# A change to a kernel

A Trainium2 kernel in Tile. Each change is traced through the code before it is run; then its result is given, and at the end why.

## The inputs

From the reference program:

~~~python
D_MODEL = 1024
BATCH = 1
SEQ = 1024
DEPTH = 1
N_BRANCH = 4
MIX_W = D_MODEL // 2
RW_N = 64
RW_H = MIX_W // RW_N
RW_RANK_W = 64
RW_RANK_A = 64
RW_RANK_G = 128
RW_GN_EPS = 64e-5
RW_COLS = 3 * MIX_W + RW_RANK_W + RW_RANK_A + RW_RANK_G
ML_H = 4
ML_DV = MIX_W // ML_H
ML_DK = ML_DV // 2
ML_CHUNK = 64
ML_COLS = 2 * ML_H * ML_DK + 2 * MIX_W + 4 * ML_H
LRU_BLOCKS = 8
LRU_BW = MIX_W // LRU_BLOCKS
LRU_CONV = 4
RG_C = 8.0
LRU_COLS = 2 * MIX_W
HG_D = 128
HG_H = MIX_W // HG_D
HG_CHUNK = 64
HG_COLS = 5 * MIX_W
D_FF = 2816
FFN_CONV = 3
NEG_BIG = -1e30
IN_SPLITS = (RW_COLS, ML_COLS, LRU_COLS, HG_COLS, N_BRANCH * D_MODEL)
N_IN = sum(IN_SPLITS)
kernel_name = "hybrid_rwkv7_mlstm_rglru_hgrn2_encoder"
_first_inputs = setup_inputs
_narrow_inputs = setup_inputs
~~~

The reference program's inputs, by name, type and shape:

~~~text
x: float32 [1, 1024, 1024]
c: float32 [1, 1024]
ada_w: float32 [1, 1024, 6144]
ada_b: float32 [1, 6144]
norm1_g: float32 [1, 1024]
w_in: float32 [1, 1024, 11024]
rw_mu: float32 [1, 1792]
rw_w0: float32 [1, 2, 512]
rw_w2: float32 [1, 2, 64, 512]
rw_a0: float32 [1, 2, 512]
rw_a2: float32 [1, 2, 64, 512]
rw_g2: float32 [1, 128, 512]
rw_kk: float32 [1, 512]
rw_ka: float32 [1, 512]
rw_rk: float32 [1, 8, 64]
rw_lnw: float32 [1, 512]
rw_lnb: float32 [1, 512]
ml_ibias: float32 [1, 2, 4]
ml_fbias: float32 [1, 2, 4]
ml_norm: float32 [1, 512]
lru_conv_w: float32 [1, 4, 512]
lru_conv_b: float32 [1, 512]
lru_wa: float32 [1, 2, 8, 64, 64]
lru_ba: float32 [1, 2, 512]
lru_wx: float32 [1, 2, 8, 64, 64]
lru_bx: float32 [1, 2, 512]
lru_lam: float32 [1, 2, 512]
hg_lb: float32 [1, 2, 512]
hg_norm: float32 [1, 512]
w_branch: float32 [1, 4, 512, 1024]
w_out: float32 [1, 1024, 1024]
norm2_g: float32 [1, 1024]
ffn_up: float32 [1, 1024, 5632]
ffn_conv_w: float32 [1, 3, 5632]
ffn_conv_b: float32 [1, 5632]
ffn_down: float32 [1, 2816, 1024]
final_g: float32 [1024]
~~~

## The kernel

This version passes the check below. Parts that the changes do not touch are left out, as marked.

~~~python
import math
from contextlib import ExitStack
from itertools import chain
import numpy as np
import concourse.bass as bass
import concourse.tile as tile
from concourse import mybir
from concourse.masks import make_identity
F32 = mybir.dt.float32
F32R = mybir.dt.float32r
U32 = mybir.dt.uint32
BF16 = mybir.dt.bfloat16
# ... lines 13 to 16 left out
P = 128
T = 1024
ADD, SUB, MUL, MAX, MIN = ALU.add, ALU.subtract, ALU.mult, ALU.max, ALU.min
class K:
# ... lines 21 to 25 left out
    def pool(self, name, bufs=1, space=None):
        if space is None:
            return self.ctx.enter_context(self.tc.tile_pool(name=name, bufs=bufs, reuse_waits="tile"))
        return self.ctx.enter_context(self.tc.tile_pool(name=name, bufs=bufs, space=space))
    def t(self, pool, shape, tag, dt=F32, **kw):
        self.n += 1
        return pool.tile(shape, dt, tag=tag, name=f"{tag}_{self.n}", **kw)
# ... lines 33 to 35 left out
    def ps(self, shape, tag=None):
        self.n += 1
        if tag is None:
            tag = self.PST[self.psturn % 2]
            self.psturn += 1
        return self.pp.tile(shape, F32, tag=tag, name=f"p{tag}_{self.n}", bufs=self.PSB[tag])
# ... lines 42 to 45 left out
        rows = self.t(wp, [P, P], f"rows{tagp}")
# ... lines 47 to 53 left out
        pt = self.ps([P, 512])
# ... lines 55 to 71 left out
        with self.tc.high_priority(offset=self.WP):
# ... lines 73 to 85 left out
    WB = {"raw": 3, "": 3, "raw_f": 1, "_f": 2}
# ... lines 87 to 102 left out
        nc.tensor.matmul(pt, lhsT=wh, rhs=uh, start=start, stop=False)
        nc.tensor.matmul(pt, lhsT=wh, rhs=ul, start=False, stop=False)
        nc.tensor.matmul(pt, lhsT=wl, rhs=uh, start=False, stop=stop)
# ... lines 106 to 110 left out
        pts = [self.ps([P, 512], tags[h]) for h in range(2)]
# ... lines 112 to 120 left out
        pt = self.ps([P, 512], self.htags[self.pturn % len(self.htags)])
# ... lines 122 to 130 left out
        src, pts, _ = pre
# ... lines 132 to 146 left out
        with self.tc.high_priority(offset=self.WP):
# ... lines 148 to 162 left out
    def split(self, src, hi, lo, hi_eng="v", lo_eng="p"):
# ... lines 164 to 182 left out
        nc.scalar.activation(e, e, AF.Exp, scale=-1.0)
        nc.scalar.activation(e, e, AF.Ln, bias=1.0)
# ... lines 185 to 293 left out
    def hg_unit(self, h, qs, fs, K2, v, o, wp):
        nc = self.nc
        NCK = T // P
# ... lines 297 to 311 left out
        def blocks(out, kt, qt):
            for c in range(NCK):
                for b in range(4):
                    t0 = c * P + 32 * b
                    mm = nc.tensor.matmul(out[32 * b:32 * b + 32, 32 * c:32 * c + 32], lhsT=kt(t0), rhs=qt(t0),
                                          start=True, stop=True, tile_position=(0, 32 * b))
            return mm
        pt = self.ps([P, 512])
# ... lines 320 to 322 left out
        for l in range(7):
            b = 1 << l
            nb = T // (2 * b)
            if l < 5:
# ... lines 327 to 333 left out
                mm = blocks(pt, lambda t: km[:, t:t + 32], lambda t: mix(Q2, t, 32, b))
                nc.vector.copy_predicated(a32, self.hgmask[:, l:l + 1, :].to_broadcast([P, NCK, 32]),
                                          pt.rearrange("p (c t) -> p c t", t=32))
            else:
                if l == 5:
                    offs = [self.ps([P, 4, P], "pc") for i in range(2)]
                for d in range(2):
                    for c in range(NCK):
                        for pr in range(P // (2 * b)):
                            base = 2 * b * pr
                            s0, t0 = (base, base + b) if d == 0 else (base + b, base)
                            mm = nc.tensor.matmul(offs[c // 4][s0:s0 + b, c % 4, t0:t0 + b],
# ... lines 346 to 350 left out
            Tn = []
            for d in range(2):
                fst, snd = (0, 1) if d == 0 else (1, 0)
# ... lines 354 to 375 left out
        for d in range(2):
# ... lines 377 to 382 left out
            st = self.t(wp, [P, NCK, P], f"hg_S{d}")
            order = list(range(NCK)) if d == 0 else list(range(NCK - 1, -1, -1))
# ... lines 385 to 406 left out
    def head_norm_T(self, o, y, wp, gcol, gate, tag, sqt="hn_sq"):
        nc = self.nc
        sq = self.t(wp, [P, 8, P], sqt)
        ss = self.t(wp, [P, 8], "hn_ss")
        nc.gpsimd.tensor_tensor(sq, o, o, op=MUL)
        nc.vector.tensor_reduce(ss, sq, axis=AX.X, op=ADD)
# ... lines 413 to 415 left out
        nc.vector.tensor_tensor(o, o, ss.unsqueeze(2).to_broadcast([P, 8, P]), op=MUL)
# ... lines 417 to 425 left out
    def ml_prep(self, ig, fg, wp, rp, dr):
        nc = self.nc
        NCK = T // P
        R = 64
# ... lines 430 to 432 left out
        nc.scalar.activation(e, e, AF.Exp, scale=-1.0)
        nc.scalar.activation(e, e, AF.Ln, bias=1.0)
# ... lines 435 to 438 left out
        gm = self.t(wp, [R, NCK], "ml_gm")
# ... lines 440 to 456 left out
        nc.vector.tensor_tensor(dec, gm, mp, op=ADD)
# ... lines 458 to 465 left out
        nc.vector.tensor_tensor(v3(w), v3(cB), gm.unsqueeze(2).to_broadcast([R, NCK, P]), op=ADD)
# ... lines 467 to 469 left out
        nc.scalar.activation(m, m, AF.Exp, scale=-1.0)
# ... lines 471 to 494 left out
    def ml_pair(self, p, qT, kT, v, hs, wp):
        nc = self.nc
        NCK = T // P
# ... lines 498 to 504 left out
        for d in range(2):
# ... lines 506 to 516 left out
            st = self.t(wp, [P, NCK, 129], f"ml_S{d}")
            order = list(range(NCK)) if d == 0 else list(range(NCK - 1, -1, -1))
            nc.gpsimd.memset(st[:, order[0], :], 0.0)
            for g in range(0, NCK - 1, 3):
                pt = self.ps([P, 512])
                cs = order[g:min(g + 3, NCK - 1)]
                for i, c in enumerate(cs):
                    for hh in range(2):
                        mm = nc.tensor.matmul(pt[64 * hh:64 * hh + 64, 129 * i:129 * i + 129],
# ... lines 526 to 533 left out
        for hh in range(2):
# ... lines 535 to 537 left out
            for d in range(2):
# ... lines 539 to 542 left out
                for c in range(NCK):
                    nc.scalar.activation(x[:, c, :], x[:, c, :], AF.Exp,
                                         bias=self.mlcol["cB"][:, c, 32 * d + h:32 * d + h + 1])
                D.append(x)
            for i in range(2):
                pt = self.ps([P, 4, P])
                for c4 in range(4):
                    sl = slice((4 * i + c4) * P, (4 * i + c4 + 1) * P)
                    mm = nc.tensor.matmul(pt[:, c4, :], lhsT=kT[r, sl], rhs=qT[r, sl], start=True, stop=True)
# ... lines 552 to 554 left out
            for d in range(2):
                num = self.t(wp, [P, NCK, 129], f"ml_num{d}")
                for g in range(0, NCK, 3):
                    n = min(3, NCK - g)
                    pt = self.ps([P, 512])
                    for i in range(n):
# ... lines 561 to 563 left out
                        mm = nc.tensor.matmul(o, lhsT=Qd[d][r, c * P:(c + 1) * P], rhs=St[d][r, c, :],
# ... lines 565 to 578 left out
    NB = 2
    def rw_params(self):
# ... lines 581 to 583 left out
        self.rw_b2 = self.t(self.cp, [P, 2, 8], "rw_b2")
        self.rw_omm = self.t(self.cp, [P, 14], "rw_omm")
        self.rw_hmu = self.t(self.cp, [P, 14], "rw_hmu")
        self.rw_sel = self.t(self.cp, [P, 4, 2], "rw_sel")
# ... lines 588 to 594 left out
        for h in range(2):
            hr = slice(64 * h, 64 * h + 64)
            nc.vector.tensor_scalar(self.rw_sel[hr, :, h], self.c("rw_rk", 0, 4)[hr], 0.5, None, op0=MUL)
    def rw_setup(self, wp):
# ... lines 599 to 604 left out
        for tl, nm in ((self.rw_mask, "k_rwm"), (self.rw_lm, "k_rwl"), (self.rw_half, "k_half")):
            nc.sync.dma_start(out=tl, in_=a[nm])
        W = P * self.NB
# ... lines 608 to 610 left out
        NC = 2 * self.NB
# ... lines 612 to 614 left out
        self.rw_turn = 0
        self.rw_M = {}
    def rw_proj(self, ct, x, wp, qb=2):
# ... lines 618 to 621 left out
        def evac(h, sl, pt):
            nc.scalar.activation(q[:, 1 + 512 * h:513 + 512 * h], pt, AF.Copy, scale=self.rw_hmu[:, ct:ct + 1])
            nc.scalar.activation(x[:, sl], pt, AF.Copy, scale=self.rw_omm[:, ct:ct + 1])
# ... lines 625 to 631 left out
    def rw_project(self, wp, extra):
        nc, a = self.nc, self.a
        NT = T // P
# ... lines 635 to 638 left out
        x = nc.scalar.activation(lor[0:64], lor[0:64], AF.Tanh)
# ... lines 640 to 642 left out
        for j in range(4):
# ... lines 644 to 652 left out
            for h in range(2):
                sl = slice(512 * h, 512 * h + 512)
# ... lines 655 to 658 left out
            for h in range(4):
                sl = slice(256 * h, 256 * h + 256)
# ... lines 661 to 672 left out
    def rw_v(self, j, wp):
        nc = self.nc
        NT = T // P
# ... lines 676 to 678 left out
        for i in range(2):
            pt = self.ps([P, 4, P], ("pc", "py")[i])
            for c in range(4):
                nc.tensor.transpose(pt[:, c, :], v[:, (4 * i + c) * P:(4 * i + c + 1) * P], self.ident)
            nc.scalar.copy(vt[:, 4 * i:4 * i + 4, :], pt)
        nc.scalar.dma_start(out=self.dV[:, :, P * j:P * j + P].rearrange("n p c -> p n c"), in_=vt)
    paturn = 0
    def pat(self):
        self.paturn += 1
        return ("pa", "pt")[self.paturn % 2]
    def rw_lin_split(self, lor, wp):
# ... lines 690 to 696 stand in the diff
            nc.scalar.dma_start(out=self.dLx[x, r, :], in_=hi[r].bitcast(F32))
            nc.scalar.dma_start(out=self.dLx[x, hs[1 - x], :], in_=lo[r].bitcast(F32))
        for x, nm in enumerate(("rw_w2", "rw_a2")):
            raw = tl("th%d" % x, F32).rearrange("p (d c) -> p d c", d=2)
            for r in hs:
# ... lines 702 to 714 stand in the diff
        W = P * NB
        if j == 0:
            self.lx = self.t(wp, [P, 2, 2, W], "rw_lx", dt=F32R)
            for d in range(2):
# ... lines 719 to 739 stand in the diff
        W = P * NB
        sl = slice(P * n0, P * n0 + W)
        rkk = self.t(wp, [P, 3, W], "rw_in", bufs=2)
        nc.sync.dma_start(out=rkk, in_=self.dIn[j, :, :, sl])
        r, k, kk = rkk[:, 0, :], rkk[:, 1, :], rkk[:, 2, :]
        sw, av = lin
        nc.gpsimd.tensor_scalar(sw, sw, 0.5, 0.5, op0=MUL, op1=ADD)
        cum = self.t(wp, [P, W], "rw_tmp", bufs=3)
        rv = slice(None) if d == 0 else slice(None, None, -1)
        nc.vector.tensor_tensor_scan(cum[:, rv], self.rw_rst, sw[:, rv], 0.0, op0=MUL, op1=ADD)
        G = sw
        nc.scalar.activation(G, cum, AF.Exp, scale=-CW)
        iG = cum
        nc.scalar.activation(iG, cum, AF.Exp, scale=CW)
# ... lines 754 to 760 stand in the diff
        hrs = [slice(0, 64), slice(64, P)]
        for h, hr in enumerate(hrs):
            nc.vector.tensor_tensor(ar[hr, :, 0, h, a0], cs(kk)[hr, :, a0], cs(G)[hr, :, a1], op=MUL)
            nc.gpsimd.tensor_copy(out=ar[hr, :, 0, h, c0], in_=cs(kk)[hr, :, c0])
            nc.vector.tensor_tensor(ar[hr, :, 1, h, :], cs(r)[hr], cs(G)[hr], op=MUL)
        nc.gpsimd.tensor_copy(out=gc, in_=cs(G)[:, :, g0])
        b = self.t(wp, [P, W], "rw_tmp", bufs=3)
        nc.vector.scalar_tensor_tensor(b, av, 1.0, kk, op0=ADD, op1=MUL)
        for h, hr in enumerate(hrs):
            nc.vector.scalar_tensor_tensor(bk[hr, :, h, :], cs(b)[hr], -0.5, cs(iG)[hr], op0=MUL, op1=MUL)
        nc.gpsimd.tensor_scalar(av, av, self.rw_kah[:, j:j + 1], self.rw_omka[:, j:j + 1], op0=MUL, op1=ADD)
        nc.gpsimd.tensor_tensor(av, av, k, op=MUL)
# ... lines 773 to 812 stand in the diff
        NC = 2 * NB
        for nm in ("uv", "mv"):
            x = b[nm] = self.t(wp, [P, 2, NC, 2, 64], "rw_" + nm, bufs=2)
            for d in range(2):
                for h in range(2):
                    hc = P * j + 64 * h
                    nc.sync.dma_start(out=x[64 - 64 * h:P - 64 * h, d, :, h, :],
                                      in_=self.dV[n0[d]:n0[d] + NB, :, hc:hc + 64].rearrange("n (e t) v -> t (n e) v", e=2))
        btm = b["btm"] = self.t(wp, [P, 2, NC, P], "rw_btm", bufs=2)
        for d in range(2):
            bk = b["bk"][d]
            pt = self.ps([P, NC, P], self.pat())
            for c in range(NC):
                nc.tensor.transpose(pt[:, c, :], bk[:, c, :, :], self.ident)
            nc.scalar.copy(btm[:, d], pt)
    def rw_solve(self, b, wp):
        nc = self.nc
        NC = 2 * self.NB
        cb = b["cb"]
        rs = lambda q: slice(32 * q, 32 * q + 32)
        c16 = self.t(wp, [P, 2 * NC, 16], "rw_c16")
        for q in range(4):
            src = cb[rs(q)].rearrange("p d c t -> p (d c) t")
            o = 32 * (q % 2)
            nc.scalar.activation(c16[rs(q)], src[:, :, o:o + 16], AF.Copy, scale=self.rw_half[rs(q), 0:1])
            nc.vector.scalar_tensor_tensor(c16[rs(q)], src[:, :, o + 16:o + 32], self.rw_half[rs(q), 1:2],
                                           c16[rs(q)], op0=MUL, op1=ADD)
        turn = b["i"] % 2
        self.dq.dma_start(out=self.dA[turn].rearrange("(g u) (s t) -> (u s) g t", u=8, t=16), in_=c16)
        SB = self.t(wp, [64, 272], "rw_SB")
        pr = self.t(wp, [64, 256], "rw_pr")
        S1 = pr[:, :256].rearrange("p (s t) -> p s t", t=16)
        nc.sync.dma_start(out=SB[0:32, :256], in_=self.dA[turn, 0:32])
        nc.sync.dma_start(out=S1[32:64].rearrange("p s t -> p (s t)"), in_=self.dA[turn, 32:64])
        nc.scalar.copy(SB[32:64, :256].rearrange("p (s t) -> p s t", t=16), S1[32:64].rearrange("p s t -> p t s"))
        ST = self.rw_ST
        def view(x, w, o, n):
            return x.rearrange("p (x w) -> p x w", w=w)[:, :, o:o + 16 * n].rearrange("p x (i c) -> p x i c",
                                                                                     c=16)[:, :, :, :n]
        G = self.t(wp, [64, 64], "rw_G")
        nc.vector.tensor_copy(out=view(ST, 34, 1, 1), in_=view(SB, 34, 1, 1))
        for n in (2, 4, 8):
            x = 8 // n
            bij, tii, tjj, xij = [view(y, 34 * n, o, n) for y, o in ((SB, n), (ST, 0), (ST, 17 * n), (ST, n))]
            g3 = G[:, :x * n * n].rearrange("p (x i j) -> p x i j", x=x, i=n)
            m = min(n, 4)
            p4 = pr[:, :x * m * n * n].rearrange("p (x i j k) -> p x i j k", x=x, i=m, j=n)
            for l, r, o in ((bij, tjj, g3), (tii, g3, xij)):
                for i in range(0, n, m):
                    for y in range(x):
                        nc.vector.tensor_tensor(p4[:, y], l[:, y, i:i + m].unsqueeze(2).to_broadcast([64, m, n, n]),
                                                r[:, y].rearrange("p k j -> p j k").unsqueeze(1).to_broadcast(
                                                    [64, m, n, n]), op=MUL)
                    nc.vector.tensor_reduce(o[:, :, i:i + m], p4, axis=AX.X, op=ADD)
        self.dq.dma_start(out=self.dT[turn], in_=ST[:, :256])
        T16 = b["T16"] = self.t(wp, [P, 2 * NC, 16], "rw_T16")
        nc.sync.dma_start(out=T16, in_=self.dT[turn].rearrange("(g u) (s t) -> (u s) g t", u=8, t=16))
    def rw_second(self, b, wp):
        nc = self.nc
        NB = self.NB
        NC = 2 * NB
        cb = b["cb"]
        fl = lambda x: x.rearrange("p d m t -> p (d m t)")
        rs = lambda q: slice(32 * q, 32 * q + 32)
        blk = lambda q, d, m, sb: cb[rs(q), d, m, 32 * sb:32 * sb + 32]
        R = self.t(wp, [P, 2, NC, 32], "rw_R")
        RT = self.t(wp, [P, 2, NC, 32], "rw_RT")
        E = self.t(wp, [P, 2, NC, 32], "rw_E")
        T16 = b["T16"].rearrange("p (d m) t -> p d m t", d=2)
        nc.scalar.activation(R[:, :, :, 0:16], T16, AF.Copy, scale=self.rw_half[:, 0:1])
        nc.vector.tensor_scalar(R[:, :, :, 16:32], T16, self.rw_half[:, 1:2], None, op0=MUL)
        nc.vector.transpose(fl(RT), fl(R))
        dm = [(d, m) for d in range(2) for m in range(NC)]
# ... lines 886 to 929 stand in the diff
        M = self.rw_M
        if j not in M:
            M[j] = self.t(wp, [P, 2, 2, 64], f"rw_M{j}")
            nc.gpsimd.memset(M[j], 0.0)
# ... lines 934 to 993 stand in the diff
                src = ysb[hr, d] if d == 0 else ysb[hr, d, ::-1, :]
                hc = P * j + 64 * h
# ... lines 996 to 1004 stand in the diff
        lnw, lnb, g2 = [self.t(wp, [P, 512], f"ro_{i}") for i in range(3)]
        nc.sync.dma_start(out=lnw, in_=a["rw_lnw"].to_broadcast([P, 512]))
        nc.sync.dma_start(out=lnb, in_=a["rw_lnb"].to_broadcast([P, 512]))
        nc.sync.dma_start(out=g2, in_=a["rw_g2"][0])
        sg = self.t(wp, [P, T], "ro_sg")
        nc.sync.dma_start(out=sg, in_=self.dSG)
        coef = self.t(wp, [P, NT, 8], "ro_coef")
        nc.vector.tensor_tensor(coef, self.rw_coef[:, 0], self.rw_coef[:, 1], op=ADD)
        h8 = lambda x: x.rearrange("p (h v) -> p h v", v=64)
        bc = lambda x: x.unsqueeze(2).to_broadcast([P, 8, 64])
        for n in range(NT):
# ... lines 1016 to 1036 left out
            pg = self.ps([P, 512], "pc")
            nc.tensor.matmul(pg, lhsT=sg[:, P * n:P * n + P], rhs=g2, start=True, stop=True)
            nc.vector.tensor_tensor(y, y, pg, op=MUL)
            pt = self.ps([P, 4, P], "pc")
# ... lines 1041 to 1043 left out
            nc.scalar.copy(yT, pt)
            nc.scalar.dma_start(out=dY[:, P * n:P * n + P].rearrange("(j p) t -> p j t", p=P), in_=yT)
    def gates(self, dG, i0, i1):
        nc = self.nc
        c0 = 1792 + 1552 + 1024 + 2560
        nxt = self.wsplit(self.win(c0 + P * i0), 8)
        for i in range(i0, i1):
            w = nxt
            pts = [self.ps([P, 512], "big") for h in range(2)]
            for k in range(8):
                if k == 1 and i + 1 < i1:
                    nxt = self.wsplit(self.win(c0 + P * (i + 1)), 8)
                for h in range(2):
                    sl = slice(512 * h, 512 * h + 512)
                    self.mm3(pts[h], w[k][0], w[k][1], self.uh[k][:, sl], self.ul[k][:, sl], k == 0, k == 7)
                if k < 7:
                    yield
            for h in range(2):
                sl = slice(512 * h, 512 * h + 512)
                g = self.t(self.wpool, [P, 512], "gt", bufs=2)
                nc.scalar.activation(g, pts[h], AF.Tanh, scale=0.5)
                nc.scalar.dma_start(out=dG[i][:, sl], in_=g)
            yield
    def proj_gen(self, src, evac):
        w = self.wsplit(src, 8)
        pts = [self.ps([P, 512], "big") for h in range(2)]
        for k in range(8):
            for h in range(2):
                sl = slice(512 * h, 512 * h + 512)
                self.mm3(pts[h], w[k][0], w[k][1], self.uh[k][:, sl], self.ul[k][:, sl], k == 0, k == 7)
            if k < 7:
                yield
        for h in range(2):
            evac(h, slice(512 * h, 512 * h + 512), pts[h])
        yield
    def tail_fill(self, gen, n):
        with self.tc.issue_after(self.last_mm0.ins):
            for _ in range(n):
                next(gen, None)
        with self.tc.issue_after(self.last_mm.ins):
            for _ in gen:
                pass
    def fill(self, mm, n=1):
        self.credit += n * self.rate
        while self.credit >= 1:
            self.credit -= 1
            with self.tc.issue_after(mm.ins):
                next(self.filler, None)
    def rwkv(self, dr, dG, es, extra):
        nc = self.nc
# ... lines 1094 to 1100 stand in the diff
        self.dV = self.t(dr, [NT, P, 512], "dV")
        self.dYr = self.t(dr, [2, NT, P, 512], "dYr")
        self.dSG = self.t(dr, [P, T], "dSG")
        self.rw_coef = self.t(self.cp, [P, 2, NT, 8], "rw_coef")
        lp = es.enter_context(self.tc.tile_pool(name="rwl", bufs=1, reuse_waits="tile"))
        self.rw_setup(lp)
        vp = es.enter_context(self.tc.tile_pool(name="rwv", bufs=1, reuse_waits="tile"))
        with self.tc.tile_pool(name="rwp", bufs=1, reuse_waits="tile") as wp:
            self.rw_project(wp, extra)
            for j in range(self.VA):
                self.rw_v(j, vp)
# ... lines 1112 to 1150 stand in the diff
    N2P = (1, 3)
    TP = (1, 3)
    SL = (1, 3)
    SP = (3,)
    SR = 6
    ADK = 6
    ADK0 = 5
    AP = 0
    def ada(self, g0, g1, wp, G=4, bufs=2, ks=8, pend=None):
        nc = self.nc
        n = 128 * G
        for g in range(g0, g1, G):
            w = self.t(wp, [P, 8, n], "ada_w", bufs=bufs)
            nc.sync.dma_start(out=w, in_=self.a["ada_w"][0, :, P * g:P * g + n].rearrange("(k p) c -> p k c", p=P))
            nb = 1 if pend is None else 4
# ... lines 1166 to 1170 left out
            if ks < 8:
                acc = self.t(wp, [P, n], "ada_acc1", bufs=nb)
                for k in range(ks, 8):
                    x = acc if k == ks else w[:, k, :]
                    if pend is None:
                        nc.gpsimd.tensor_scalar(x, w[:, k, :], self.sc[:, k:k + 1], 1.0, op0=MUL, op1=MUL)
                    else:
                        nc.scalar.activation(x, w[:, k, :], AF.Copy, scale=self.sc[:, k:k + 1])
                    if k > ks:
                        nc.gpsimd.tensor_tensor(acc, acc, x, op=ADD)
                accs.append(acc)
            if pend is None:
                self.ada_end([(g, accs)], "pa", G)
            else:
                pend.append((g, accs))
    def ada_end(self, pend, tag, G):
        nc = self.nc
        pt = self.ps([P, 512], tag)
        for i, (g, accs) in enumerate(pend):
            for x in range(G):
                for q, acc in enumerate(accs):
                    nc.tensor.matmul(pt[:, G * i + x:G * i + x + 1], lhsT=acc[:, P * x:P * x + P], rhs=self.ones,
                                     start=(q == 0), stop=(q == len(accs) - 1))
        for i, (g, _) in enumerate(pend):
            nc.vector.tensor_tensor(self.mod[:, g:g + G], pt[:, G * i:G * i + G], self.c("ada_b", g, G), op=ADD)
    def norm1_load(self, wp):
        NT = T // P
# ... lines 1198 to 1200 left out
    def norm1_stats(self, wp):
        nc = self.nc
        x = self.n1x
        for n in range(T // P):
            ss = self.t(wp, [P, 1], "n1_ss", bufs=2)
            sq = self.t(wp, [P, T], "n1_sq")
            nc.scalar.activation(sq, x[n], AF.Square, accum_out=ss)
            nc.vector.tensor_scalar(ss, ss, 1.0 / T, 1e-6, op0=MUL, op1=ADD)
            nc.scalar.activation(ss, ss, AF.Sqrt)
            nc.vector.reciprocal(ss, ss)
            nc.vector.tensor_scalar(x[n], x[n], ss, None, op0=MUL)
    def norm1(self, wp, ks):
# ... lines 1213 to 1215 left out
        for k in ks:
            u = self.t(wp, [P, T], "n1_u", bufs=2)
            for i in range(2):
                pt = self.ps([P, 512], ("ps", "pt")[i])
# ... lines 1220 to 1224 left out
                else:
                    nc.scalar.activation(u[:, sl], pt, AF.Identity, scale=self.g1[:, k:k + 1],
                                         bias=self.mod[:, k:k + 1])
# ... lines 1228 to 1236 left out
    def run(self):
        nc, a, tc = self.nc, self.a, self.tc
        NT = T // P
        self.up = self.pool("up")
        self.wpool = self.pool("wpool")
        dr = self.ctx.enter_context(tc.tile_pool(name="dr", bufs=1, space=bass.MemoryType.DRAM))
# ... lines 1243 to 1252 left out
        with ExitStack() as es:
            wp = es.enter_context(tc.tile_pool(name="st", bufs=1, reuse_waits="tile"))
# ... lines 1255 to 1287 left out
        with tc.tile_pool(name="rwo", bufs=1, side="right", reuse_waits="tile") as wp:
            self.rw_post(dY[0], wp)
        ml = ExitStack()
        vp = ml.enter_context(tc.tile_pool(name="mlv", bufs=1, side="right", reuse_waits="tile"))
        mv = self.t(vp, [P, NT, 4, 129], "ml_v")
# ... lines 1293 to 1298 left out
                pt = self.ps([P, 4, P], "ps")
# ... lines 1300 to 1342 left out
        with ml as es:
# ... lines 1344 to 1350 left out
            with ExitStack() as e2:
# ... lines 1352 to 1355 left out
                bias = self.t(wp, [P, 1], "ml_b")
# ... lines 1357 to 1376 left out
            hs, q, kk = {}, {}, {}
# ... lines 1378 to 1461 left out
        wp = es.enter_context(tc.tile_pool(name="wo", bufs=1, reuse_waits="tile"))
        rs = [None] * 2
# ... lines 1464 to 1469 left out
        def w_out(i):
            sl = HS[i]
            ss = self.t(wp, [P, 512], "n2_ss", bufs=2)
            for k in range(8):
                pt = self.ps([P, 512], "pc")
# ... lines 1475 to 1497 left out
            pt = self.ps([P, 512], "ps")
# ... lines 1499 to 1505 left out
            r = self.ps([P, 512], "pt")
# ... lines 1507 to 1528 left out
        wp = es.enter_context(tc.tile_pool(name="ffu", bufs=1, reuse_waits="tile"))
# ... lines 1530 to 1544 left out
        def t_sums():
            for k in range(4):
# ... lines 1547 to 1560 left out
                lx = [self.t(fp, [P, T], "hT", dt=F32R, bufs=10) for _ in range(2)]
# ... lines 1562 to 1644 left out
        s1 = strassen(1)
# ... lines 1646 to 1662 left out
        wp = self.pool("ff")
# ... lines 1664 to 1699 left out
            pt = [self.ps([P, 512], t) for t in (("pc", "ps"), ("pa", "py"))[n % 2]]
# ... lines 1701 to 1723 left out
        pt = self.ps([P, 512])
# ... lines 1725 to 1736 left out
        tl, sqs = [], []
# ... lines 1738 to 1743 left out
                      (7, [self.ps([P, 512], "pc"), self.ps([P, 512], "pc")], self.ps([P, 512], "ps"))]
# ... lines 1745 to 1752 left out
        for i, (n, pt, ss) in enumerate(tl):
# ... lines 1754 to 1820 left out
~~~

## The check

Each version is built for the chip and then run in the instruction-level simulator with its race detector on. The run must end, and the outputs must be finite and agree with the reference within bounds. A version can fail by a data race, a semaphore race, a deadlock, NaN or inf, wrong values, a read of memory that it has not written, or a refusal by the build. The simulator fills memory that was never written with NaN and refuses most reads of bytes that still belong to an earlier tile. Tile gives a tile its slot at its first write; tiles of one tag take their slots in the order in which the code first writes them, while other ready work may be reordered; a deadlock over slots is found when the kernel is built. The race detector takes semaphore waits and drains, with what follows from them, as order. Queue order serves between TensorE's matmuls and transposes, except in the row-tile case below; on another engine it does not order a compute instruction's write after an earlier compute instruction's read, whatever the distance. It also counts as data races, when nothing orders them, two engines on one PSUM bank and 32-partition quadrant, reads included; two matmuls from different row tiles of one tiling mode into one bank and quadrant; and two Pool instructions in which different Q7 cores both read or both write the same 16 partitions, the cores being counted from each operand's start partition. A wait on an engine's compute instruction covers its earlier compute instructions. Most reads of SBUF or PSUM bytes last written under another tensor's name are refused, padding included.

## Change 1, to the kernel above

~~~diff
--- before.py
+++ after.py
@@ -690,7 +690,7 @@
         nc, a = self.nc, self.a
         hs = (slice(0, 64), slice(64, P))
         tl = lambda tag, dt=F32R: self.t(wp, [P, T], "lru_" + tag, dt=dt)
-        hi, lo, wl = tl("s00"), tl("s01"), tl("s10").rearrange("p (d c) -> p d c", d=2)
+        hi, lo = tl("s00"), tl("s01")
         nc.scalar.copy(hi, lor)
         nc.vector.tensor_tensor(lo, lor, hi.bitcast(F32), op=SUB)
         for x, r in enumerate(hs):
@@ -702,13 +702,13 @@
                 nc.sync.dma_start(out=raw[r], in_=a[nm][0].rearrange("d i c -> i d c"))
             w = tl("a2%d" % x).rearrange("p (d c) -> p d c", d=2)
             nc.vector.tensor_copy(out=w, in_=raw)
+            wl = tl("s1%d" % x).rearrange("p (d c) -> p d c", d=2)
+            nc.gpsimd.memset(wl[hs[1 - x]].bitcast(F32), 0.0)
             nc.gpsimd.tensor_tensor(wl[hs[x]], raw[hs[x]], w[hs[x]].bitcast(F32), op=SUB)
             for d in range(2):
-                nc.sync.dma_start(out=self.dLw[:, :, 2 * x + d, :].rearrange("j p c -> p j c"),
-                                  in_=w[:, d].rearrange("p (j c) -> p j c", c=P).bitcast(F32))
-        for d in range(2):
-            nc.sync.dma_start(out=self.dLw[:, :, 4 + d, :].rearrange("j p c -> p j c"),
-                              in_=wl[:, d].rearrange("p (j c) -> p j c", c=P).bitcast(F32))
+                for y, t in ((0, w), (4, wl)):
+                    nc.sync.dma_start(out=self.dLw[:, :, y + 2 * x + d, :].rearrange("j p c -> p j c"),
+                                      in_=t[:, d].rearrange("p (j c) -> p j c", c=P).bitcast(F32))
     def rw_lin(self, j, bt, wp):
         nc = self.nc
         NB = self.NB
@@ -719,21 +719,23 @@
                 n0 = bt * NB if d == 0 else T // P - NB - bt * NB
                 nc.sync.dma_start(out=self.lx[:, d].bitcast(F32),
                                   in_=self.dLx[:, :, P * n0:P * n0 + W].rearrange("x p t -> p x t"))
-        lw = self.t(wp, [P, 6, P], "rw_lw", dt=F32R)
+        lw = self.t(wp, [P, 8, P], "rw_lw", dt=F32R)
         nc.sync.dma_start(out=lw.bitcast(F32), in_=self.dLw[j])
         out = []
         for d in range(2):
             lin = []
-            for x, rows in enumerate((slice(0, 64), slice(64, P))):
+            pt = self.ps([P, 2, W], self.pat())
+            for x in range(2):
+                for y in range(2):
+                    nc.tensor.matmul(pt[:, x, :], lhsT=lw[:, 4 * y + 2 * x + d, :], rhs=self.lx[:, d, x, :],
+                                     start=(y == 0), stop=(y == 1))
+            for x in range(2):
                 o = self.t(wp, [P, W], f"rw_l{x}", bufs=3)
-                pt = self.ps([P, W], self.pat())
-                nc.tensor.matmul(pt, lhsT=lw[:, 2 * x + d, :], rhs=self.lx[:, d, x, :], start=True, stop=False)
-                nc.tensor.matmul(pt, lhsT=lw[rows, 4 + d, :], rhs=self.lx[rows, d, x, :], start=False, stop=True)
-                nc.scalar.activation(o, pt, AF.Tanh, scale=0.5, bias=self.rw_b2[:, x, 4 * d + j:4 * d + j + 1])
+                nc.scalar.activation(o, pt[:, x, :], AF.Tanh, scale=0.5, bias=self.rw_b2[:, x, 4 * d + j:4 * d + j + 1])
                 lin.append(o)
             out.append(lin)
         return out
-    def rw_dir(self, j, d, n0, lin, wp):
+    def rw_dir(self, j, d, n0, lin, gc, wp):
         nc = self.nc
         CW = math.exp(-0.5)
         NB = self.NB
@@ -754,7 +756,6 @@
         ar = self.t(wp, [P, 2 * NB, 2, 2, 64], "rw_AR", bufs=6)
         NC = 2 * NB
         bk = self.t(wp, [P, NC, 2, 64], "rw_BK", bufs=2)
-        gc = self.t(wp, [P, NC], "rw_gc", bufs=6)
         cs = lambda x: x.rearrange("p (c s) -> p c s", s=64)
         a0, a1, c0, g0 = ((slice(1, 64), slice(0, 63), slice(0, 1), 63) if d == 0 else
                           (slice(0, 63), slice(1, 64), slice(63, 64), 0))
@@ -773,40 +774,44 @@
         for h, hr in enumerate(hrs):
             (nc.gpsimd if h < self.BKP else nc.vector).tensor_tensor(bk[hr, :, 1 - h, :], cs(av)[hr], cs(iG)[hr], op=MUL)
         nc.gpsimd.tensor_tensor(av, r, av, op=MUL)
-        return ar, bk, gc, av
+        return ar, bk, av
     def rw_first(self, j, bt, lin, wp):
         nc = self.nc
         NT, NB = T // P, self.NB
         NC = 2 * NB
         n0 = [bt * NB, NT - NB - bt * NB]
         cb = self.t(wp, [P, 2, NC, P], "rw_cb", bufs=3)
-        ops = []
+        gc = self.t(wp, [P, 2, NC], "rw_gc", bufs=3)
+        ops = [self.rw_dir(j, d, n0[d], lin[d], gc[:, d], wp) for d in range(2)]
+        b = dict(j=j, bt=bt, n0=n0, ar=[o[0] for o in ops], bk=[o[1] for o in ops], gc=gc, cb=cb, i=self.rw_turn)
+        self.rw_turn += 1
+        yield b
         for d in range(2):
-            ops.append(self.rw_dir(j, d, n0[d], lin[d], wp))
-        for d in range(2):
-            ar, bk, _, _ = ops[d]
-            for h in range(2):
-                hr, ho = slice(64 * h, 64 * h + 64), slice(64 - 64 * h, P - 64 * h)
-                pt = self.ps([P, NC, P], self.pat())
-                for c in range(NC):
-                    nc.tensor.matmul(pt[:, c, :], lhsT=bk[hr, c, :, :], rhs=ar[hr, c, :, h, :], start=True, stop=True)
+            ar, bk, _ = ops[d]
+            hrs = [(slice(64 * h, 64 * h + 64), slice(64 - 64 * h, P - 64 * h)) for h in range(2)]
+            pts = [self.ps([P, NC, P], self.pat()) for h in range(2)]
+            for c in range(NC):
+                for h, (hr, _) in enumerate(hrs):
+                    nc.tensor.matmul(pts[h][:, c, :], lhsT=bk[hr, c, :, :], rhs=ar[hr, c, :, h, :], start=True, stop=True)
+            for h, (hr, ho) in enumerate(hrs):
+                pt = pts[h]
                 for o, rows, x in ((cb[hr, d], hr, pt[hr]),
                                    (ar[ho, :, :, h, :], ho, pt[ho].rearrange("p c (x t) -> p c x t", x=2))):
                     m = self.rw_mask[rows, d]
                     if len(o.shape) == 4:
                         m = m.rearrange("p (x t) -> p x t", x=2)
                     nc.vector.tensor_tensor(o, x, m.unsqueeze(1).to_broadcast(list(o.shape)), op=MUL)
-        b = dict(j=j, bt=bt, n0=n0, ar=[o[0] for o in ops], gc=[o[2] for o in ops], cb=cb, i=self.rw_turn)
-        self.rw_turn += 1
-        self.rw_solve(b, wp)
+            if d == 1:
+                self.rw_solve(b, wp)
+            yield
+        pt = self.ps([P, 2, NB, 2], self.pat())
         for d in range(2):
-            pt = self.ps([P, NB, 2], self.pat())
             for n in range(NB):
-                nc.tensor.matmul(pt[:, n, :], lhsT=ops[d][3][:, P * n:P * n + P], rhs=self.rw_sel[:, j, :],
+                nc.tensor.matmul(pt[:, d, n, :], lhsT=ops[d][2][:, P * n:P * n + P], rhs=self.rw_sel[:, j, :],
                                  start=True, stop=True)
-            nc.scalar.copy(self.rw_coef[:, d, n0[d]:n0[d] + NB, 2 * j:2 * j + 2], pt)
-        b["bk"] = [o[1] for o in ops]
-        return b
+        for d in range(2):
+            nc.scalar.copy(self.rw_coef[:, d, n0[d]:n0[d] + NB, 2 * j:2 * j + 2], pt[:, d])
+        yield
     def rw_btm(self, b, wp):
         nc = self.nc
         NB, j, n0 = self.NB, b["j"], b["n0"]
@@ -886,44 +891,40 @@
         pe = self.ps([P, 2, NC, 32], "ps")
         for d, m in dm:
             for q in range(4):
-                mm = nc.tensor.matmul(pe[rs(q), d, m, :], lhsT=blk(q, d, m, q % 2), rhs=(RT, R)[d][rs(q), d, m, :],
-                                      start=True, stop=True, tile_position=(32 * q, 32 * q))
-        self.fill(mm, 2)
+                nc.tensor.matmul(pe[rs(q), d, m, :], lhsT=blk(q, d, m, q % 2), rhs=(RT, R)[d][rs(q), d, m, :],
+                                 start=True, stop=True, tile_position=(32 * q, 32 * q))
         nc.vector.tensor_tensor(E, pe, self.rw_lm.unsqueeze(2).to_broadcast([P, 2, NC, 32]), op=MUL)
+        yield
         pe = self.ps([P, 2, NC, 32], "ps")
         for d, m in dm:
             for q in range(4):
-                mm = nc.tensor.matmul(pe[rs(q), d, m, :], lhsT=E[rs(q), d, m, :], rhs=(R, RT)[d][rs(q), d, m, :],
-                                      start=True, stop=True, tile_position=(32 * q, 32 * q))
-        self.fill(mm, 2)
+                nc.tensor.matmul(pe[rs(q), d, m, :], lhsT=E[rs(q), d, m, :], rhs=(R, RT)[d][rs(q), d, m, :],
+                                 start=True, stop=True, tile_position=(32 * q, 32 * q))
         TT, Tn = R, RT
         for d in range(2):
             nc.vector.tensor_tensor(TT[:, d], (R, RT)[d][:, d], pe[:, d], op=ADD)
         nc.vector.transpose(fl(Tn), fl(TT))
+        yield
         TF = b["TF"] = self.rw_TFt[b["i"] % 2]
-        qq = lambda d: [((2 * hf, 2 * hf + 1) if d == 0 else (2 * hf + 1, 2 * hf)) for hf in range(2)]
-        pe = self.ps([P, 2, NC, 32], "ps")
-        for d in range(2):
-            for hf, (q0, q1) in enumerate(qq(d)):
-                for m in range(NC):
-                    mm = nc.tensor.matmul(pe[rs(q1), d, m, :], lhsT=blk(q0, d, m, q1 % 2), rhs=Tn[rs(q0), d, m, :],
-                                          start=True, stop=True, tile_position=(32 * q0, 32 * q1))
-        self.fill(mm)
-        for d in range(2):
-            for hf, (q0, q1) in enumerate(qq(d)):
-                nc.vector.tensor_copy(out=E[rs(q1), d], in_=pe[rs(q1), d])
-        pe = self.ps([P, 2, NC, 32], "ps")
-        for d in range(2):
-            for hf, (q0, q1) in enumerate(qq(d)):
-                for m in range(NC):
-                    mm = nc.tensor.matmul(pe[rs(q0), d, m, :], lhsT=E[rs(q1), d, m, :], rhs=TT[rs(q1), d, m, :],
-                                          start=True, stop=True, tile_position=(32 * q1, 32 * q0))
-        self.fill(mm)
-        for d in range(2):
-            for hf, (q0, q1) in enumerate(qq(d)):
-                nc.vector.tensor_copy(out=TF[rs(q0), d, :, 32 * (q1 % 2):32 * (q1 % 2) + 32], in_=pe[rs(q0), d])
+        qq = [(d, 2 * hf + d, 2 * hf + 1 - d) for d in range(2) for hf in range(2)]
+        pe = self.ps([P, NC, 32], "ps")
+        for m in range(NC):
+            for d, q0, q1 in qq:
+                nc.tensor.matmul(pe[rs(q1), m, :], lhsT=blk(q0, d, m, q1 % 2), rhs=Tn[rs(q0), d, m, :],
+                                 start=True, stop=True, tile_position=(32 * q0, 32 * q1))
+        E3 = self.t(wp, [P, NC, 32], "rw_E3")
+        nc.vector.tensor_copy(out=E3, in_=pe)
+        yield
+        pe = self.ps([P, NC, 32], "ps")
+        for m in range(NC):
+            for d, q0, q1 in qq:
+                nc.tensor.matmul(pe[rs(q0), m, :], lhsT=E3[rs(q1), m, :], rhs=TT[rs(q1), d, m, :],
+                                 start=True, stop=True, tile_position=(32 * q1, 32 * q0))
+        for d, q0, q1 in qq:
+            nc.vector.tensor_copy(out=TF[rs(q0), d, :, 32 * (q1 % 2):32 * (q1 % 2) + 32], in_=pe[rs(q0)])
         for q in range(4):
             nc.scalar.copy(TF[rs(q), :, :, 32 * (q % 2):32 * (q % 2) + 32], TT[rs(q)])
+        yield
     def rw_chain(self, b, wp):
         nc = self.nc
         NB, j = self.NB, b["j"]
@@ -934,60 +935,70 @@
         NC = 2 * NB
         ysb = self.t(wp, [P, 2, NC, 64], "rw_ysb")
         halves = [(h, slice(64 * h, 64 * h + 64), slice(64 - 64 * h, P - 64 * h)) for h in range(2)]
-        for st in range(NC):
+        prio = lambda: self.tc.high_priority(offset=self.HP)
+        def both(x, st, h, rows):
+            v = x[rows, 0, st, h, :]
+            w = x[rows, 1, NC - 1 - st, h, :]
+            return bass.AP(v.tensor, v.offset, [list(v.ap[0]), [w.offset - v.offset, 2], [1, 64]])
+        def y(st):
+            cs = (st, NC - 1 - st)
             if st % 2 == 0:
-                py = self.ps([P, 2, 2, 64], "py")
-            cs = (st, NC - 1 - st)
-            ss = []
+                self.rw_py = self.ps([P, 2, 2, 64], "py")
+            py = self.rw_py
             for d, c in enumerate(cs):
-                ar, mv = b["ar"][d], b["mv"][:, d, c]
-                if st == 0:
-                    for h, hr, _ in halves:
-                        nc.gpsimd.tensor_copy(out=mv[hr, h, :], in_=M[j][hr, d, h, :])
-                pt = self.ps([P, 64], "pc")
-                for h, hr, ho in halves:
-                    mm = nc.tensor.matmul(pt[hr, :], lhsT=ar[:, c, 0, h, :], rhs=mv[:, h, :], start=True, stop=True,
-                                          tile_position=(0, 64 * h))
-                s = self.t(wp, [P, 64], f"rw_s{d}", bufs=2)
-                if self.SE == 0:
-                    nc.scalar.copy(s, pt)
-                else:
-                    nc.vector.tensor_copy(out=s, in_=pt)
-                ss.append(s)
-            self.fill(mm, self.CF[0])
+                for h, hr, _ in halves:
+                    nc.tensor.matmul(py[hr, st % 2, d, :], lhsT=b["cb"][hr, d, c, 64:P], rhs=b["uv"][hr, d, c, h, :],
+                                     start=True, stop=False, tile_position=(64 * h, 64 * h))
             for d, c in enumerate(cs):
-                uv = b["uv"][:, d, c]
-                pu = self.ps([P, 64], "pc")
                 for h, hr, _ in halves:
-                    mm = nc.tensor.matmul(pu[hr, :], lhsT=b["TF"][hr, d, c, :], rhs=ss[d][hr, :], start=True, stop=True,
-                                          tile_position=(64 * h, 64 * h))
-                for h, hr, _ in halves:
-                    if self.UE[h] == 0:
-                        nc.scalar.copy(uv[hr, h, :], pu[hr, :])
-                    else:
-                        nc.vector.tensor_copy(out=uv[hr, h, :], in_=pu[hr, :])
-            self.fill(mm, self.CF[1])
-            for d, c in enumerate(cs):
-                gc, ar, uv, mv = b["gc"][d], b["ar"][d], b["uv"][:, d, c], b["mv"][:, d, c]
-                mo = M[j][:, d] if st == NC - 1 else b["mv"][:, d, cs[d] + 1 - 2 * d]
-                gm = self.t(wp, [P, 64], f"rw_gm{d}", bufs=2)
-                for h, hr, _ in halves:
-                    nc.gpsimd.tensor_scalar(gm[hr, :], mv[hr, h, :], gc[hr, c:c + 1], 1.0, op0=MUL, op1=MUL)
-                pm = self.ps([P, 64], "pc")
-                for h, hr, _ in halves:
-                    mm = nc.tensor.matmul(pm[hr, :], lhsT=b["btm"][:, d, c, hr], rhs=uv[:, h, :], start=True, stop=True,
-                                          tile_position=(0, 64 * h))
-                for h, hr, _ in halves:
-                    nc.vector.scalar_tensor_tensor(mo[hr, h, :], pm[hr, :], gc[hr, c:c + 1], gm[hr, :], op0=MUL, op1=ADD)
-                for h, hr, _ in halves:
-                    nc.tensor.matmul(py[hr, st % 2, d, :], lhsT=ar[:, c, 1, h, :], rhs=mv[:, h, :], start=True, stop=False,
-                                     tile_position=(0, 64 * h))
-                for h, hr, _ in halves:
-                    nc.tensor.matmul(py[hr, st % 2, d, :], lhsT=b["cb"][hr, d, c, 64:P], rhs=uv[hr, h, :], start=False,
-                                     stop=True, tile_position=(64 * h, 64 * h))
-            self.fill(mm, self.CF[2])
+                    nc.tensor.matmul(py[hr, st % 2, d, :], lhsT=b["ar"][d][:, c, 1, h, :], rhs=b["mv"][:, d, c, h, :],
+                                     start=False, stop=True, tile_position=(0, 64 * h))
             if st % 2 == 1:
                 nc.scalar.copy(ysb[:, :, st - 1:st + 1, :].rearrange("p d s v -> p s d v"), py)
+        for h, hr, _ in halves:
+            for d, c in enumerate((0, NC - 1)):
+                nc.gpsimd.tensor_copy(out=b["mv"][hr, d, c, h, :], in_=M[j][hr, d, h, :])
+        for st in range(NC):
+            cs = (st, NC - 1 - st)
+            with prio():
+                pt = self.ps([P, 2, 64], "pc")
+                for d, c in enumerate(cs):
+                    for h, hr, _ in halves:
+                        nc.tensor.matmul(pt[hr, d, :], lhsT=b["ar"][d][:, c, 0, h, :], rhs=b["mv"][:, d, c, h, :],
+                                         start=True, stop=True, tile_position=(0, 64 * h))
+                s = self.t(wp, [P, 2, 64], "rw_s", bufs=2)
+                nc.scalar.copy(s, pt)
+            yield
+            with prio():
+                pu = self.ps([P, 2, 64], "pc")
+                for d, c in enumerate(cs):
+                    for h, hr, _ in halves:
+                        nc.tensor.matmul(pu[hr, d, :], lhsT=b["TF"][hr, d, c, :], rhs=s[hr, d, :], start=True, stop=True,
+                                         tile_position=(64 * h, 64 * h))
+                for h, hr, _ in halves:
+                    nc.scalar.copy(both(b["uv"], st, h, hr), pu[hr])
+                gm = []
+                for d, c in enumerate(cs):
+                    x = self.t(wp, [P, 64], f"rw_gm{d}", bufs=2)
+                    for h, hr, _ in halves:
+                        nc.gpsimd.tensor_scalar(x[hr, :], b["mv"][hr, d, c, h, :], b["gc"][hr, d, c:c + 1], 1.0, op0=MUL, op1=MUL)
+                    gm.append(x)
+            if st:
+                y(st - 1)
+            with prio():
+                pm = self.ps([P, 2, 64], "pc")
+                for d, c in enumerate(cs):
+                    for h, hr, _ in halves:
+                        nc.tensor.matmul(pm[hr, d, :], lhsT=b["btm"][:, d, c, hr], rhs=b["uv"][:, d, c, h, :], start=True,
+                                         stop=True, tile_position=(0, 64 * h))
+                for d, c in enumerate(cs):
+                    mo = M[j][:, d] if st == NC - 1 else b["mv"][:, d, cs[d] + 1 - 2 * d]
+                    for h, hr, _ in halves:
+                        nc.vector.scalar_tensor_tensor(mo[hr, h, :], pm[hr, d, :], b["gc"][hr, d, c:c + 1], gm[d][hr, :],
+                                                       op0=MUL, op1=ADD)
+            if st == NC - 1:
+                y(st)
+            yield
         for d in range(2):
             n0 = b["n0"][d]
             for h, hr, _ in halves:
@@ -996,9 +1007,6 @@
                 nc.scalar.dma_start(out=self.dYr[d, n0:n0 + NB, :, hc:hc + 64].rearrange("n (e t) v -> t (n e) v", e=2),
                                     in_=src)
     BKP = 0
-    SE = 0
-    UE = (0, 0)
-    CF = (1, 0, 1)
     def rw_post(self, dY, wp):
         nc, a = self.nc, self.a
         NT = T // P
@@ -1094,7 +1102,7 @@
         NT = T // P
         self.dIn = self.t(dr, [4, P, 3, T], "dIn")
         self.dLx = self.t(dr, [2, P, T], "dLx")
-        self.dLw = self.t(dr, [4, P, 6, P], "dLw")
+        self.dLw = self.t(dr, [4, P, 8, P], "dLw")
         self.dA = self.t(dr, [2, 64, 256], "dA")
         self.dT = self.t(dr, [2, 64, 256], "dT")
         self.dq = nc.sync
@@ -1112,39 +1120,62 @@
         self.ptags = [("big", "big")]
         wp = es.enter_context(self.tc.tile_pool(name="rw", bufs=1, reuse_waits="tile"))
         order = [(j, bt) for bt in range(NT // self.NB) for j in range(4)]
-        prev = None
+        n = len(order)
         self.WP, self.wact = self.WP2, self.WA
         self.filler = self.gates(dG, 0, self.NG)
-        self.rate, self.credit = (8 * self.NG - self.GATE0 - self.GATE1) / (float(self.NFILL) * len(order)), 0.0
-        for _ in range(self.GATE1):
-            next(self.filler)
+        left = 8 * self.NG - self.GATE0 - self.GATE1 - 2 * self.ENDF
+        rate, credit = (left / float(n) - 4) / 4, 0.0
+        def pieces(k):
+            for _ in range(k):
+                next(self.filler, None)
+        pieces(self.GATE1)
         lin = self.rw_lin(*order[0], wp)
-        cur = self.rw_first(*order[0], lin, wp)
+        gen = self.rw_first(*order[0], lin, wp)
+        cur = next(gen)
+        for _ in gen:
+            pass
+        lin = self.rw_lin(*order[1], wp)
         for j in range(self.VA, 4):
             self.rw_v(j, vp)
-        for _ in range(self.GATE0):
-            next(self.filler)
-        for g in range(len(order) + 1):
-            if g + 1 < len(order):
-                lin = self.rw_lin(*order[g + 1], wp)
-            if cur is not None:
-                self.rw_btm(cur, wp)
-            if prev is not None:
-                with self.tc.high_priority(offset=self.HP):
-                    self.rw_chain(prev, wp)
-            if cur is not None:
-                self.rw_second(cur, wp)
-            nxt = self.rw_first(*order[g + 1], lin, wp) if g + 1 < len(order) else None
-            prev, cur = cur, nxt
-        for _ in self.filler:
-            pass
+        prev = None
+        with self.tc.manual_schedule(engines={mybir.EngineType.PE}):
+            for g in range(n + 1):
+                chn = self.rw_chain(prev, wp) if prev is not None else iter(())
+                sec = self.rw_second(cur, wp) if cur is not None else iter(())
+                fst, nxt = iter(()), None
+                for st in range(4):
+                    next(chn, None)
+                    if prev is not None:
+                        pieces(1)
+                    next(chn, None)
+                    next(sec, None)
+                    if st == 0 and g + 1 < n:
+                        fst = self.rw_first(*order[g + 1], lin, wp)
+                        nxt = next(fst)
+                    elif st:
+                        next(fst, None)
+                    if st == 2 and cur is not None:
+                        self.rw_btm(cur, wp)
+                    if st == 3 and g + 2 < n:
+                        lin = self.rw_lin(*order[g + 2], wp)
+                    if prev is None:
+                        pieces(self.GATE0 // 4)
+                    else:
+                        credit += rate if g < n else rate + self.ENDF / 2
+                        k = int(credit + 1e-6)
+                        credit -= k
+                        pieces(k)
+                next(chn, None)
+                prev, cur = cur, nxt
+            for _ in self.filler:
+                pass
         self.WP, self.wact = 300, False
     HP = 300
     GATE0 = 8
     GATE1 = 8
     VA = 2
     NG = 28
-    NFILL = 14
+    ENDF = 4
     WP2 = 2000
     WA = True
     GR = 4
~~~

### Trace

1. Diff, hunk by hunk.
- `rw_lin_split`: `wl` becomes one tile per x (tags lru_s10, lru_s11), other half memset; eight planes go to `dLw`.
- `rw_lin`: `lw` is [P, 8, P]; one PSUM tile [P, 2, W] serves both x.
- `rw_dir`: `gc` is passed in; it returns `ar, bk, av`.
- `rw_first`: becomes a generator; `rw_gc` has bufs=3; `pts` holds two PSUM tiles; `b["bk"]` is set early.
- `rw_second`: becomes a generator; `fill` is gone; `pe` shrinks to [P, NC, 32]; new tile `rw_E3`.
- `rw_chain`: becomes a generator; joint tiles over d; `both` builds an AP; `y(st)` reorders the `py` matmuls.
- `rwkv`: `dLw` grows; the loop interleaves the generators under `manual_schedule(engines={PE})`; `rw_btm(cur)` moves to `st == 2`.
- Constants: SE, UE, CF and NFILL go; ENDF comes.

2. `rw_lin_split` and `rw_lin`. For x=0, `wl[64:128]` is memset and `wl[0:64]` receives raw minus w, so all 128 rows are written before the DMA. The plane written is `y + 2 * x + d` with y in (0, 4), giving 0..7. The plane read is `4 * y + 2 * x + d`, the same numbering. The zero rows make the K=128 product equal the old K=64 one. The PSUM tile holds 2*256*4 = 2048 bytes, one bank. x=1's `start` comes after x=0's `stop`, and clearing bits leaves data in place, so x=0 keeps its sum. Closed. The pool that owns the `lru_` tags is not printed, so no space sum is formed.

3. `rw_gc`, `rw_cb` and `rw_AR` lifetimes. At trip g the batches prev, cur and nxt are live. `rw_gc` and `rw_cb` take one tile each per batch with bufs=3, and `rw_AR` takes two per batch with bufs=6. The batch before prev finished its chain at trip g-1. These fit.

4. `rw_l1` lifetime. `av` is last read by the coefficient matmuls, reached by the fourth `next` on the generator, at st=3. `rw_lin(*order[g + 2], wp)` follows in the same st=3. It needs two slots of three, and its predecessors' readers are earlier in the code. Closed.

5. `rw_BK` lifetime. The unchanged line is `bk = self.t(wp, [P, NC, 2, 64], "rw_BK", bufs=2)`. `rw_dir` runs once per d, so each batch takes both slots. Before the change, `rw_btm(cur, wp)` ran ahead of `rw_first(*order[g + 1], ...)`, so cur's two tiles had had their last read before nxt wrote its own. Does the new order keep that?

6. Trip g=0, by hand. cur is batch 0, with tiles B0 (d=0) and B1 (d=1) in the two slots. Their readers are the `pts` matmuls, already issued, and the transposes in `rw_btm`: `bk = b["bk"][d]` then `nc.tensor.transpose(pt[:, c, :], bk[:, c, :, :], self.ident)`.
- st=0: `nxt = next(fst)` runs `rw_dir` for both d. It first writes B2 and B3, the third and fourth tiles of the tag. B2 needs B0's slot and B3 needs B1's.
- st=1: `next(fst, None)` issues `nc.tensor.matmul(pts[h][:, c, :], lhsT=bk[hr, c, :, :], ...)` with bk = B2.
- st=2: `next(fst, None)` issues the same with B3; only then does `if st == 2 and cur is not None: self.rw_btm(cur, wp)` issue the transposes that read B0 and B1.
So B2's first write waits for a release that needs transposes later in the code.

7. Can the transposes move ahead? `manual_schedule` names PE, and its name suggests that PE keeps the written order. That alone would put the B2 matmuls ahead of the transposes. The question can also be settled without it. `rw_btm` takes `self.ps([P, NC, P], self.pat())`, and `pat` alternates only between "pa" and "pt". At st=1 `rw_first` took one tile of each for B2, and at st=2 one of each for B3. Tiles of one tag are first written in code order, so btm's pa or pt tile cannot be first written before the st=1 tiles of that tag are. Those are first written by matmuls reading B2.

8. The cycle. B2's first write needs B0 released; B0's release needs batch 0's d=0 transposes; those need their pa/pt slot after the st=1 tiles' first writes; those writes are matmuls that read B2. Other ready work cannot break it, and more PSUM buffers would not alter the first-write order. It is met at g=0. Every later g with `g + 1 < n` repeats it.

9. `rw_second`. `qq` gives (0,0,1), (0,2,3), (1,1,0), (1,3,2). The first `pe` receives quadrants 1, 3, 0, 2, each from one row tile, so `E3` reads only written bytes. The second receives 0, 2, 1, 3. Closed.

10. The AP in `both`. The d step is NC*128 + (NC-1-2*st)*128 elements; with NC=4 that is 896 at st=0 and 128 at st=3, positive and inside the [P, 2, NC, 2, 64] tile. Dim 0 keeps the partition step. Rows `hr` of head h are the rows that the dV DMA leaves unwritten. Closed.

11. `y(st)`. `py` is 2*2*64*4 = 1024 bytes, one bank. The first loop issues `start=True, stop=False` for d=0 (h=0,1) and then for d=1. The Trainium skill's page on PSUM says that such a first matmul clears the written bits of the whole 2 KiB bank over its quadrants. For h=0 both d values use quadrants 0 and 1, so d=1's start clears d=0's bits. The second loop's `start=False` for d=0 then overwrites the `cb`·`uv` part in place of adding. The d=1 columns still accumulate. On a chip the forward outputs would be finite and wrong. The old code finished each d's pair before the next d's start. This is a second, certain fault, visible only in a run.

12. PSUM banks in `rw_first`. `pts[0]` comes from row tile 0 and `pts[1]` from row tile 64, and two successive `pat` calls give different tags, hence different banks. No conflict appears there.

13. Weighing. Two faults are certain. The `y` reordering is a fault too, but it needs a finished build and a run. The `rw_BK` cycle of step 8 stands in the way of scheduling at trip 0 and is found when the kernel is built. The forecast is a deadlock over slots, with the accumulation fault of step 11 behind it.

Verdict before the run: it deadlocks (chance of passing: 2 in 100).

### Result

The version deadlocked.

~~~text
DeadlockException: Deadlock detected!
Tile rw_lx_787_4369 (needed by I-4370, InstDMACopy from kernel.py::720) is waiting for a slot of tag 'rw_lx' of pool 'rw' (bufs=1); all of that tag's slots are held by rw_lx_511_2583.
Tile rw_mv_774_4254 (needed by I-4425, InstTensorCopy from kernel.py::960) is waiting for a slot of tag 'rw_mv' of pool 'rw' (bufs=2); all of that tag's slots are held by rw_mv_611_3193, rw_mv_684_3685.
Tile rw_in_642_3379 (needed by I-3380, InstDMACopy from kernel.py::745) is waiting for a slot of tag 'rw_in' of pool 'rw' (bufs=2); all of that tag's slots are held by rw_in_580_2973, rw_in_585_2998.
Tile rw_lw_707_3820 (needed by I-3821, InstDMACopy from kernel.py::723) is waiting for a slot of tag 'rw_lw' of pool 'rw' (bufs=1); all of that tag's slots are held by rw_lw_617_3255.
Tile rw_tmp_589_3014 (needed by I-3015, InstTensorScalarPtr from kernel.py::769) is waiting for a slot of tag 'rw_tmp' of pool 'rw' (bufs=3); all of that tag's slots are held by rw_tmp_581_2976, rw_tmp_584_2989, rw_tmp_586_3001.
Tile rw_BK_583_2981 (needed by I-2991, InstTensorScalarPtr from kernel.py::771) is waiting for a slot of tag 'rw_BK' of pool 'rw' (bufs=2); all of that tag's slots are held by rw_BK_524_2616, rw_BK_529_2641.
Tile rw_uv_773_4249 (needed by I-4250, InstDMACopy from kernel.py::824) is waiting for a slot of tag 'rw_uv' of pool 'rw' (bufs=2); all of that tag's slots are held by rw_uv_610_3188, rw_uv_683_3680.
Tile w_hi_596_3039 (needed by I-3041, InstTensorCopy from kernel.py::95) is waiting for a slot of tag 'w_hi' of pool 'wpool' (bufs=3); all of that tag's slots are held by w_hi_504_2525, w_hi_507_2531, w_hi_593_3033.
Tile w_raw_694_3730 (needed by I-3731, InstDMACopy from kernel.py::82) is waiting for a slot of tag 'w_raw' of pool 'wpool' (bufs=3); all of that tag's slots are held by w_raw_595_3037, w_raw_652_3429, w_raw_655_3435.
If the tiles on a line above must be live at the same time, raise bufs= for their tag or give some of them another tag.
[cut]
~~~

## Trying a fix

Steps 5 to 8 found this: rw_BK_583_2981, needed at line 771, is trip 0's B2; its holders rw_BK_524_2616 and rw_BK_529_2641 are B0 and B1. Issuing rw_btm(cur, wp) before rw_first releases both without more space. Step 11's accumulation fault is mended too.

~~~diff
--- before.py
+++ after.py
@@ -950,5 +950,4 @@
                     nc.tensor.matmul(py[hr, st % 2, d, :], lhsT=b["cb"][hr, d, c, 64:P], rhs=b["uv"][hr, d, c, h, :],
                                      start=True, stop=False, tile_position=(64 * h, 64 * h))
-            for d, c in enumerate(cs):
                 for h, hr, _ in halves:
                     nc.tensor.matmul(py[hr, st % 2, d, :], lhsT=b["ar"][d][:, c, 1, h, :], rhs=b["mv"][:, d, c, h, :],
@@ -1150,4 +1149,6 @@
                     next(chn, None)
                     next(sec, None)
+                    if st == 0 and cur is not None:
+                        self.rw_btm(cur, wp)
                     if st == 0 and g + 1 < n:
                         fst = self.rw_first(*order[g + 1], lin, wp)
@@ -1155,6 +1156,4 @@
                     elif st:
                         next(fst, None)
-                    if st == 2 and cur is not None:
-                        self.rw_btm(cur, wp)
                     if st == 3 and g + 2 < n:
                         lin = self.rw_lin(*order[g + 2], wp)
~~~

The transposes now precede the next batch's writes and matmuls, so both rw_BK slots come free. rw_uv, rw_mv and rw_btm still need only prev and cur, two slots each. In y, each d now stops before the next d starts, so no partial sum loses its written bits. No tile grows. The remaining risk is another slot cycle or a race under the fixed PE order that the first deadlock hid; passing looks likelier than not. Chance of passing: 77 in 100.

The patched version passed the check.

The first hunk mends `y`, and the other two move `rw_btm`. The run confirms that the three hunks together let the build finish and the outputs agree; it tests neither mend alone, and the patched version was not run on a chip. The patch cures both faults. It gives up the place of `rw_btm` at st=2, where its transposes lay between later pieces. `bufs=4` for `rw_BK` would be another place to mend, at 4096 more bytes per partition, with the space untested.

## Why change 1 failed

Two rules decide it: a tile gets its slot at its first write, and so waits there until a slot of its tag is released; and tiles of one tag are first written in code order. Before the change, `rw_btm(cur, wp)` was written ahead of `rw_first(*order[g + 1], lin, wp)`, which kept two slots enough. The change wrote it after the next batch's `pts` matmuls, and the order of the pa and pt tiles holds its transposes behind matmuls that read the tile waiting for the slot.

For the second fault, the Trainium skill's page on PSUM gives the rule: a first matmul clears the written bits of its whole bank over the quadrants it writes, so a sum still open there is overwritten by its next matmul. The old loop closed each d's sum before it opened the next.

On a chip. The build stops while the instructions are being ordered, so no program exists and nothing reaches a chip.

The trace in hindsight. The forecast was right. Steps 5 to 8 decided it, and the message's `rw_BK` line confirms waiter and holders. Step 7 leans first on what the name `manual_schedule` suggests, then gives a tag-order argument that does not need it. Step 2 leaves the space of the `lru_` pool open because its owner is not printed; the patched version was built and ran with it.

Step 11's second fault was never met in a run, since the failing version stopped in the build. It rests on the PSUM rule and the code of `y`. The patched version mends it and gave right values, which agrees with step 11 but does not show what the unmended order would have given.

To carry over. When a loop is cut into interleaved pieces, check each tag whose slots cannot hold the tiles of both batches: the old batch's last reader must not be held, by tag order or by an engine's fixed order, behind work that needs the new tile. When matmuls are regrouped, check that no sum in a PSUM bank and quadrant still has a matmul to come when another one opens there with `start=True`.
